# A change to a kernel

A Trainium2 kernel in Tile. Each change is traced through the code before it is run; then its result is given, and at the end why.

## The inputs

From the reference program:

~~~python
D_MODEL = 1024
BATCH = 1
SEQ = 256
DEPTH = 2
GRID_W = 64
CTX_LEN = 256
EPS = 1e-6
N_MOD = 6
MIX_WIDTH = D_MODEL
SGU_DIM = MIX_WIDTH // 4
SGU_HEADS = 4
SGU_HEAD_DIM = SGU_DIM // SGU_HEADS
SGU_CHUNK = 128
S5_DIM = MIX_WIDTH // 4
S5_GROUP = 16
S5_GROUPS = S5_DIM // S5_GROUP
S5_STATE = 64
GLA_DIM = MIX_WIDTH - SGU_DIM - S5_DIM
GLA_HEADS = 8
GLA_DV = GLA_DIM // GLA_HEADS
GLA_DK = GLA_DV // 2
GLA_KEY_DIM = GLA_HEADS * GLA_DK
GLA_RANK = 16
GLA_GATE_TEMP = 16.0
GLA_CHUNK = 64
PEER_HEADS = 8
PEER_NKEYS = 128
PEER_EXPERTS = PEER_NKEYS * PEER_NKEYS
PEER_QDIM = 256
PEER_HALF = PEER_QDIM // 2
PEER_TOPK = 16
PEER_TOKEN_BLOCK = 128
IN_SPLITS = (SGU_DIM, SGU_DIM, S5_DIM, GLA_KEY_DIM, GLA_KEY_DIM, GLA_DIM, GLA_DIM, GLA_RANK, GLA_RANK)
IN_WIDTH = sum(IN_SPLITS)
kernel_name = 'hybrid_sgu_s5_gla_peer_flow_block'
~~~

The reference program's inputs, by name, type and shape:

~~~text
x: float32 [1, 256, 1024]
c: float32 [1, 1024]
ctx: float32 [1, 256, 1024]
c_ctx: float32 [1024]
w_mod: float32 [2, 1024, 6144]
b_mod: float32 [2, 6144]
norm1_g: float32 [2, 1024]
norm2_g: float32 [2, 1024]
w_in: float32 [2, 1024, 2336]
w_out: float32 [2, 1024, 1024]
sgu_w: float32 [2, 4, 128, 128]
sgu_b: float32 [2, 4, 128]
s5_lambda_re: float32 [2, 2, 16, 64]
s5_lambda_im: float32 [2, 2, 16, 64]
s5_b_re: float32 [2, 2, 16, 64, 16]
s5_b_im: float32 [2, 2, 16, 64, 16]
s5_c_re: float32 [2, 2, 16, 16, 64]
s5_c_im: float32 [2, 2, 16, 16, 64]
s5_log_step: float32 [2, 2, 16]
s5_d: float32 [2, 256]
s5_w_glu: float32 [2, 256, 512]
gla_w_gate: float32 [2, 2, 16, 256]
gla_b_gate: float32 [2, 2, 256]
gla_norm_g: float32 [2, 512]
peer_w_query: float32 [2, 1024, 2048]
peer_sub_keys: float32 [2, 2, 8, 128, 128]
peer_expert_u: float32 [2, 16384, 1024]
peer_expert_v: float32 [2, 16384, 1024]
final_norm_g: float32 [1024]
~~~

## The kernel

This version passes the check below. Parts that the changes do not touch are left out, as marked.

~~~python
import math
from contextlib import ExitStack
from itertools import chain
import concourse.bass as bass
import concourse.tile as tile
from concourse import mybir
from concourse._compat import with_exitstack
from concourse.masks import make_identity
F32 = mybir.dt.float32
F32R = mybir.dt.float32r
F16 = mybir.dt.float16
I32 = mybir.dt.int32
U32 = mybir.dt.uint32
AF = mybir.ActivationFunctionType
OP = mybir.AluOpType
# ... lines 16 to 18 left out
EPS = 1e-6
TRP = "bank"
TAG = {"prT": "pr", "prN": "pr", "sgp": "pr", "growp": "pr", "eu1": "pr", "opp": "pr", "zp": "pr", "trp": TRP, "modp": "mod", "modc": "mod"}
BANKS = {"pr": 4, "mod": 1, "bank": 3}
# ... lines 23 to 29 stand in the diff
KEEP = 4
TOGETHER = {0: 4, 1: 3}
SPILL = {0: 22, 1: 0}
AHEAD = 2
ERAW = 5
GPS = 4
# ... lines 36 to 42 stand in the diff
    return bass.AP(tensor=ap.tensor, offset=ap.offset + off, ap=[list(ap.ap[0])] + [list(d) for d in dims])
class Kernel:
    def __init__(self, tc, ins, out, dbg=None):
        self.tc, self.nc, self.i, self.out, self.dbg = tc, tc.nc, ins, out, dbg
    def after(self, *ins):
        es = ExitStack()
        for q in ins:
            es.enter_context(self.tc.issue_after(q.ins))
        return es
    def pool(self, name, side="left", **k):
        return self.tc.tile_pool(name=name, side=side, reuse_waits="tile", **{"bufs": 1, **k})
    def show(self, name, ap):
        if self.dbg is not None:
            self.dbg(self, name, ap)
    def split(self, hi, lo, src, lo_eng=None, hi_eng=None):
        nc = self.nc
        (hi_eng or nc.scalar.copy)(hi, src)
        self.last_lo = (lo_eng or nc.vector).tensor_tensor(lo, src, hi.bitcast(F32), op=OP.subtract)
    def mm3(self, out, pairs):
        n, tot = 0, 3 * len(pairs)
        for (lh, ll), (rh, rl) in pairs:
            for a, b in ((lh, rh), (lh, rl), (ll, rh)):
                self.nc.tensor.matmul(out, a, b, start=n == 0, stop=n == tot - 1)
                n += 1
    def rstd(self, dst, ss, cnt):
        nc = self.nc
        nc.vector.tensor_scalar(dst, ss, 1.0 / cnt, EPS, op0=OP.mult, op1=OP.add)
        sh = list(dst.shape)
        nc.gpsimd.tensor_tensor(dst, dst, self.neghalf[:, 0:1].to_broadcast(sh), op=OP.pow)
    def raw(self):
        return self.mix.tile([128, 1024], F32, name="raw", bufs=3)
    def load_w(self, src, lo_eng=None):
        nc, p = self.nc, self.mix
        out = []
        for z in range(2):
            raw = self.raw()
            self.last_w = nc.sync.dma_start(raw, src[:, 1024 * z:1024 * z + 1024])
            hi = p.tile([128, 4, 256], F32R, name="whi", bufs=3)
            lo = p.tile([128, 4, 256], F32R, name="wlo", bufs=3)
            self.split(hi, lo, raw.rearrange("p (c n) -> p c n", c=4), lo_eng=lo_eng or nc.gpsimd)
            out.append((hi, lo))
        return out
    def bank(self, shape, name="bank"):
        t = self.ps.tile([128, 512], F32, name=name, tag=TAG.get(name, "bank"), bufs=BANKS[TAG.get(name, "bank")])
        n = 1
        for s in shape[1:]:
            n *= s
        v = t[:shape[0], :n]
        if len(shape) == 3:
            v = v.rearrange("p (a b) -> p a b", b=shape[2])
        elif len(shape) == 4:
            v = v.rearrange("p (a b c) -> p a b c", b=shape[2], c=shape[3])
        return v
    def setup(self):
# ... lines 97 to 102 stand in the diff
        self.tiny = p.tile([128, 1, 1, 1], F16, name="tiny")
        nc.vector.memset(self.tiny, 2.0 ** -12)
        small = p.tile([128, 3], F32, name="small")
        self.neghalf, self.eps, self.one = (small[:, k:k + 1] for k in range(3))
# ... lines 107 to 112 left out
        for d, op in ((0, OP.is_ge), (1, OP.is_le)):
            m = p.tile([128, 64], I32, name=f"mask{d}")
            nc.vector.tensor_scalar(m, dif, 0, None, op0=op)
            self.mask.append(m)
        self.eye16 = p.tile([128, 16], F32, name="eye16")
        nc.vector.tensor_reduce(self.eye16, self.ident.rearrange("p (a b) -> p b a", b=16), axis=AX.X, op=OP.add)
# ... lines 119 to 124 left out
        idr = self.ident.rearrange("p (a b) -> p b a", b=32)
# ... lines 126 to 146 left out
    def mod_gen(self, l, blocks, load, bank, pool, whole=True):
# ... lines 148 to 174 left out
    def mod_row(self, l, s, ty, pool, bufs=2, bank=None, name="gaterow"):
        nc = self.nc
        row = pool.tile([128, 1024], F32, name=name, bufs=bufs)
# ... lines 178 to 184 left out
    def norm_T(self, l, which, xs, blocks, pool, nat=None, stats=None, apart=()):
# ... lines 186 to 189 left out
        pairs = sorted({b // 2 for b in blocks})
        xs = dict(xs)
        for pr in pairs:
            bs = [b for b in blocks if b // 2 == pr]
            st = pool.tile([128, 2, 2], F32, name="nstat", bufs=2)
# ... lines 195 to 326 left out
    def s5_weights(self, l, p, ins, bank, big, piece, done):
# ... lines 328 to 334 left out
        mag = piece("mag", 0, 0)
# ... lines 336 to 385 left out
        for _ in range(3):
# ... lines 387 to 390 left out
        def turns(cur):
            tt = wide("rt", [128, 2, 2, 8, 32])
            R = [piece("R", d, 0) for d in range(2)]
# ... lines 394 to 418 left out
        for d in range(2):
# ... lines 420 to 426 left out
            bk = [bb[:, z, js, :][:, :, None, :].to_broadcast([128, 8, 8, 16]) for z in range(2)]
            for z in range(2):
# ... lines 429 to 432 left out
                EW = piece("EW", d, z)
# ... lines 434 to 443 left out
        for d in range(2):
# ... lines 445 to 448 left out
            for z in range(2):
                tt = wide("ftt", [128, 8, 9, 16])
                f = piece("FK", d, z)
                cr = bc[:, 2, js, :][:, :, None, :].to_broadcast([128, 8, 9, 16])
                ci = bc[:, 3, js, :][:, :, None, :].to_broadcast([128, 8, 9, 16])
# ... lines 454 to 458 left out
                if z == 0:
                    v.tensor_tensor(fl, fl, tl, op=OP.subtract)
                else:
                    v.scalar_tensor_tensor(fl, fl, -1.0, tl, op0=OP.mult, op1=OP.subtract)
                fk.append(f)
                yield
            kb = bank([128, 2, 128], "kbp")
# ... lines 466 to 470 left out
            for z in range(2):
                done("FK", d, z, fk[z])
# ... lines 473 to 480 left out
            v.scalar_tensor_tensor(kp[:, q, 7, :], self.eye16, dv[:, q:q + 1], kp[:, q, 7, :], op0=OP.mult, op1=OP.add)
        nc.scalar.dma_start(self.kd[l].rearrange("h p x -> p h x"), kp.rearrange("p h t c -> p h (t c)"))
        if l > 0:
# ... lines 484 to 493 stand in the diff
        v = nc.vector
        EW, FK, R, mag = (self.s5w[k] for k in ("EW", "FK", "R", "mag"))
        G4 = lambda nm: self.row([128, 2, 512], nm)
        uT = G4("uT")
        for g, b in enumerate(self.proj_T(w, 0, 512)):
            nc.scalar.copy(uT[:, g].rearrange("p (s m) -> p s m", s=8), b.rearrange("p (m s) -> p s m", s=8))
# ... lines 500 to 505 left out
        v.tensor_copy(d0, mag[:, 0, 0].rearrange("p (d j) -> p d j", d=2)[:, :, :, None].to_broadcast([128, 2, 8, 64]))
# ... lines 507 to 512 left out
        for d in range(2):
            e = []
            for z in range(2):
                b = self.bank([128, 8, 64], f"eu{d}")
                for g in range(16):
                    rhs = u2[:, g, :] if d == 0 else view(u2[:, g, 32:33], [[-32, 2], [1, 32]])
                    hf = slice(64 * (g % 2), 64 * (g % 2) + 64)
                    mm = nc.tensor.matmul(b[hf, g // 2, :], EW[:, d, z, g // 2, hf], rhs, start=True, stop=True)
                e.append(b.rearrange("p j m -> p (j m)"))
            eu.append(e)
        yield mm
        for d in range(2):
            gs, ts = G4("gs"), G4("ts")
            e = eu[d]
            Rr = R[:, d, 0, 0].rearrange("p j m -> p (j m)")
            Ri = R[:, d, 0, 1].rearrange("p j m -> p (j m)")
# ... lines 529 to 532 left out
            for z, zz in ((0, zr), (1, zi)):
                if d == 0:
                    v.tensor_tensor_scan(ts[:, z], dd, zz, 0.0, op0=OP.mult, op1=OP.add)
                else:
                    r = lambda a: view(a[:, 511:512], [[-1, 512]])
                    v.tensor_tensor_scan(r(ts[:, z]), r(dd), r(zz), 0.0, op0=OP.mult, op1=OP.add)
# ... lines 539 to 541 left out
            Rr, Ri = R[:, d, 0, 0, :, src], R[:, d, 0, 1, :, src]
            for z in range(2):
                nc.gpsimd.memset(hin[:, z, d, :, zc:zc + 1], 0.0)
                v.tensor_tensor(t[0], g[z], Rr, op=OP.mult)
                v.tensor_tensor(t[1], g[1 - z], Ri, op=OP.mult)
# ... lines 547 to 559 stand in the diff
                for odd in range(2):
                    g = 8 * q + 2 * gg + odd
                    hf = slice(64 * odd, 64 * odd + 64)
                    for n, (d, z) in enumerate(((0, 0), (0, 1), (1, 0), (1, 1))):
                        if d == 0:
                            rhs = FK[hf, 0, z, g // 2, 1:9, :].rearrange("p k c -> p (k c)")
                        else:
                            rhs = view(FK[hf, 1, z, g // 2, 8, 0:1], [[-16, 8], [1, 16]])
                        nc.tensor.matmul(bb[odd][:, gg, :], hin[hf, z, d, g // 2, :], rhs, start=n == 0, stop=False)
                for odd in range(2):
                    g = 8 * q + 2 * gg + odd
                    mm = nc.tensor.matmul(bb[odd][:, gg, :], u2[:, g, :], D[:, g, :], start=False, stop=True)
            for odd in range(2):
                src = bb[odd].rearrange("p g (t c) -> p t g c", c=16)
                dst = view(gy[:, 0, 128 * q + 16 * odd:128 * q + 16 * odd + 1], [[256, 8], [32, 4], [1, 16]])
                for h in range(2):
                    nc.scalar.activation(dst[:, 4 * h:4 * h + 4], src[:, 4 * h:4 * h + 4], AF.Gelu_apprx_tanh)
            yield mm
        self.show("gy", gy)
        n = 512 - c_out
        gyT = G4("gyT")
        for q in range(2):
            b = self.bank([128, 8, 64], "gyp")
            for t in range(8):
                nc.tensor.transpose(b[:, t, :], gy[:, t, q * 128:(q + 1) * 128], self.ident[:64, :64])
            nc.scalar.copy(gyT[:, q, :].rearrange("p (n t) -> p t n", t=8), b)
        wg = G4("wglu")
        nc.sync.dma_start(wg, self.i["s5_w_glu"][l])
        for q in range(2):
            zz = []
            for m in (q, q + 2):
                b = self.bank([128, n], f"zp{m // 2}")
                for k in range(2):
                    mm = nc.tensor.matmul(b, wg[:, k, m * 128:(m + 1) * 128], gyT[:, k, c_out:], start=k == 0, stop=k == 1)
                zz.append(b)
            sg = self.row([128, n], "s5sg")
            nc.scalar.activation(sg, zz[1], AF.Sigmoid)
            nc.vector.tensor_tensor(self.cat[:, 2 + q, c_out:], sg, zz[0], op=OP.mult)
        yield mm
    def sgu(self, l, bs_v, c_out, p):
        nc = self.nc
        nb = 4 - c_out // 128
        vg = p.tile([128, nb, 256], F32, name="sguv", tag="sguv", bufs=1)
        with self.after(*self.last_exp):
            for k, b in enumerate(bs_v):
                nc.scalar.activation(vg[:, k, :], b, AF.Gelu_apprx_tanh)
        yield
        sq = p.tile([128, nb, 256], F32, name="sgusq", bufs=1)
        nc.gpsimd.tensor_tensor(sq, vg, vg, op=OP.mult)
        st = p.tile([128, 2, nb * 4], F32, name="sgust", bufs=1)
        nc.vector.tensor_reduce(st[:, 0], sq.rearrange("p b (h d) -> p (b h) d", d=64), axis=AX.X, op=OP.add)
        self.rstd(st[:, 1], st[:, 0], 64)
        nc.vector.tensor_tensor(vg.rearrange("p b (h d) -> p (b h) d", d=64), vg.rearrange("p b (h d) -> p (b h) d", d=64),
                                st[:, 1][:, :, None].to_broadcast([128, nb * 4, 64]), op=OP.mult)
# ... lines 614 to 621 left out
        for pr in range(2):
            b = self.bank([128, nb, 128], "sgp")
            for k in range(nb):
# ... lines 625 to 628 left out
            t = p.tile([128, nb, 128], F32, name="sgut", tag="sgusq", bufs=1)
            nc.vector.tensor_tensor(t, b, bs[:, pr, :][:, None, :].to_broadcast([128, nb, 128]), op=OP.add)
            c = self.cat[:, pr, c_out:]
# ... lines 632 to 639 left out
    def evac_pos(self, dst, b, c0, scale=1.0):
# ... lines 641 to 646 left out
    def projections(self, l, c_out, sp):
        nc, i = self.nc, self.i
        n = 512 - c_out
        blocks = range(c_out // 128, 4)
        W = lambda k: self.load_w(i["w_in"][l, k])
# ... lines 652 to 686 left out
        sg = self.sgu(l, self.proj_N(W(1), blocks), c_out, sp)
        next(sg)
        yield "sv"
        yield from sg
# ... lines 691 to 700 left out
    def gate_logs(self):
        nc, v = self.nc, self.nc.vector
        self.la, e2 = [], []
        for d in range(2):
            la, e = self.row([128, 2, 512], "la"), self.row([128, 2, 512], "e")
            for g in range(2):
                b = self.bank([128, 512], "zap")
                self.za = nc.tensor.matmul(b, self.wup[:, d, g * 128:(g + 1) * 128], self.zT, start=True, stop=True)
                v.tensor_scalar(la[:, g], b, self.bup[:, d, g:g + 1], None, op0=OP.add)
            v.scalar_tensor_tensor(e, la, -1.0, la, op0=OP.mult, op1=OP.max)
            self.la.append(la), e2.append(e)
        tab = nc.scalar.preload_act_table_set("natural_log_exp_and_others")
        self.tc.keep_in_program_order(tab)
        with self.tc.issue_after(tab.ins):
            for d in range(2):
                nc.scalar.activation(e2[d], e2[d], AF.Exp, scale=-1.0)
            for d in range(2):
                nc.scalar.activation(e2[d], e2[d], AF.Ln, bias=self.one[:, 0:1])
# ... lines 719 to 743 stand in the diff
                else:
                    r = lambda a: view(a[:, 511:512], [[-1, 512]])
                    v.tensor_tensor_scan(r(bcum[:, g]), r(reset[1]), r(la[:, g]), 0.0, op0=OP.mult, op1=OP.add)
# ... lines 747 to 770 stand in the diff
                bg = bcum[:, g].rearrange("p (c s) -> p c s", s=64)[:, first_o:, :]
                v.tensor_tensor(tg, bg, bg[:, :, ref:ref + 1].to_broadcast([128, nch, 64]), op=OP.subtract)
            nc.scalar.activation(qr[:, :, o], t[:, :, o], AF.Exp, scale=S)
            v.tensor_tensor(qr[:, :, o], qr[:, :, o], qT[:, :, o], op=OP.mult)
            self.last_exp.append(nc.scalar.activation(t[:, :, o], t[:, :, o], AF.Exp, scale=-S))
            v.tensor_tensor(t[:, :, o], t[:, :, o], kT[:, :, o], op=OP.mult)
            KR.append(t), QR.append(qr)
            qe = bcum
# ... lines 779 to 786 stand in the diff
            kvb = [self.bank([128, 2, 4, 64], f"kvp{c2}") for c2 in range(2)]
            kn, dec = KN[d], DEC[d]
            for g in range(2):
                for c in range(8):
                    rs = slice(64 * (c % 2), 64 * (c % 2) + 64)
                    for hh in range(4):
                        h = 4 * g + hh
# ... lines 794 to 800 stand in the diff
                for a, c in zip(order[1:-1], order[2:]):
                    v.scalar_tensor_tensor(sin[:, g, c, :], sin[:, g, a, :], dec[:, 8 * g + a:8 * g + a + 1],
                                           kvb[a % 2][:, g, a // 2, :], op0=OP.mult, op1=OP.add)
            SIN.append((sin, order[0]))
            yield mm
            kr, qr = KR[d], QR[d]
            for hh in range(4):
                b = self.bank([128, 8, 64], f"scp{hh % 2}").rearrange("p (g k) t -> p g k t", g=2)
                hs = slice(32 * hh, 32 * hh + 32)
                for g in range(2):
                    for blk in range(b0, 4):
                        for c2 in range(2):
                            ps = slice(blk * 128 + c2 * 64, blk * 128 + c2 * 64 + 64)
                            mm = nc.tensor.matmul(b[64 * c2:64 * c2 + 64, g, blk, :], kr[hs, g, ps], qr[hs, g, ps],
                                             start=True, stop=True, tile_position=(32 * hh, 64 * c2))
                mk = self.mask[d][:, None, :].to_broadcast([128, 4 - b0, 64])
                if d == 0:
                    for g in range(2):
                        v.copy_predicated(at[:, hh, g, b0:], mk, b[:, g, b0:])
                else:
                    t1 = self.row([128, 2, 4, 64], "at1")
# ... lines 822 to 824 left out
                    nc.gpsimd.tensor_tensor(at[:, hh, :, b0:], at[:, hh, :, b0:], t1[:, :, b0:], op=OP.add)
            yield mm
        self.show("at", at)
        with self.after(*self.last_exp):
# ... lines 829 to 835 stand in the diff
            two = [diag[(2 * n + d) % 4] for d in range(2)]
            for d, (sin, c0) in enumerate(SIN):
                ks = [k for k in range(2) if pair[k] != c0]
                src = sin[:, :, pair[0]:pair[1] + 1:2, :][:, :, ks[0]:ks[-1] + 1, :]
                for hh in range(4):
                    hs = slice(32 * hh, 32 * hh + 32)
                    (nc.scalar.copy, v.tensor_copy)[hh % 2](two[d][hs, :, ks[0]:ks[-1] + 1, 64 * hh:64 * hh + 64], src[hs])
            ob = self.bank([128, 512], "opp")
            for k, c in enumerate(pair):
                rs = slice(64 * (c % 2), 64 * (c % 2) + 64)
                for g in range(2):
                    ops = [(slice(256 * g, 256 * g + 256), QE[d][:, g, 64 * c:64 * c + 64], two[d][:, g, k, :], (0, 64 * k))
                           for d in range(2) if c != SIN[d][1]]
                    for hh in range(4):
                        hs = slice(64 * (4 * g + hh), 64 * (4 * g + hh) + 64)
                        ops.append((hs, at[rs, hh, g, c // 2, :], vn[rs, c // 2, hs], (64 * (c % 2), 64 * k)))
                    for z, (cs, a, r, tp) in enumerate(ops):
                        mm = nc.tensor.matmul(ob[64 * k:64 * k + 64, cs], a, r, start=z == 0, stop=z == len(ops) - 1,
                                              tile_position=tp)
            for _ in range(FILL[0] * (2 if first_o else 1)):
                next(self.fill, None)
# ... lines 857 to 863 stand in the diff
            if n % 2 == 0:
                tb = [self.bank([128, 2, 256], "otp") for _ in range(2)]
            for m in range(4):
                t_ = tb[m // 2][:, m % 2].rearrange("p (q s t) -> p q s t", s=2, t=64)[:, :, pair[0] % 2]
                nc.tensor.transpose(t_, on[:, 0, 2 * m:2 * m + 2, :].rearrange("p h d -> p (h d)"), self.ident)
            if n % 2 == 1:
                for m in range(4):
                    c_, t_, gain = self.cat[:, 4 + m], tb[m // 2][:, m % 2], self.gng[:, m:m + 1]
# ... lines 872 to 877 left out
            yield mm
    def row(self, shape, name):
        return self.rowp.tile(shape, F32, name=name, tag="row", bufs=4)
    def behind(self, mm, gen, n, force=False):
        with self.after(*([mm] if force and mm is not None else [])):
            for _ in range(n):
                next(gen, None)
    def mixer(self, l):
        nc, i = self.nc, self.i
        full = l < DEPTH - 1
        c_out = 0 if full else 256
        n = 512 - c_out
        blocks = range(c_out // 128, 4)
        with ExitStack() as es:
            self.mix = es.enter_context(self.pool(f"mix{l}"))
            self.ps = es.enter_context(self.pool(f"psm{l}", bufs=8, space=PSUM))
            with self.pool(f"s5_{l}", side="right") as self.s5:
                place = self.s5_store()
                kp = es.enter_context(self.pool(f"kz{l}"))
# ... lines 897 to 899 left out
                with self.pool(f"nrm{l}") as norm_pool:
                    self.fill = self.mod_gen(l, range(4, 10), self.mod_load, self.bank, self.mix)
                    if l == 0:
                        with self.pool(f"s5t{l}", side="right") as s5t:
                            mg = self.mod_gen(l, (0, 2, 1, 3), self.mod_load, self.bank, self.mix)
                            self.extra = norm_pool
                            ins = self.s5_loads(l, s5t)
                            for _ in range(4):
                                next(mg)
                            for b in range(4):
                                self.xk[b] = self.row([128, 1024], f"x{b}")
                                nc.sync.dma_start(self.xk[b], self.xd[b])
                            sw = self.s5_weights(l, s5t, ins, self.bank, 4, place, lambda *a: None)
                            while next(sw) != "turns":
                                pass
                            for _ in mg:
# ... lines 916 to 918 left out
                            with self.after(*self.last_norm):
                                for _ in sw:
# ... lines 921 to 924 left out
                cp = es.enter_context(self.pool(f"cat{l}"))
                self.qT = cp.tile([128, 2, 512], F32, name="qT")
                self.cat = cp.tile([128, 8, 512], F32, name="cat")
# ... lines 928 to 930 left out
                sp = es.enter_context(self.pool(f"sgu{l}"))
                with self.pool(f"s5r{l}", side="right") as self.s5r:
                    with self.after(*([self.last_mod] if l == 0 else [])):
                        w2 = self.load_w(i["w_in"][l, 2])
                    if l > 0:
# ... lines 936 to 949 stand in the diff
                self.h2n = self.selp.tile([128, 1024], F32, name="h2n")
            with self.pool(f"res{l}", side="right") as rp:
                xs = {}
                w0 = self.load_w(i["w_out"][l, 0])
                for b in blocks:
                    xs[b] = self.row([128, 1024], f"xr{b}")
                    nc.sync.dma_start(xs[b], self.xd[b])
                gr = {ty: self.mod_row(l, 2, ty, rp) for ty in sorted({b // 2 for b in blocks})}
                cT = (self.hp.tile([128, 8, 512], F32R, name="hTh", bufs=1),
                      self.hp.tile([128, 8, 512], F32R, name="hTl", bufs=1))
                for c in range(0, 8, 2):
                    s = (slice(None), slice(c, c + 2), slice(c_out, 512))
                    self.split(cT[0][s], cT[1][s], self.cat[s])
                self.hT = cT
                ss = rp.tile([128, 4, 4], F32, name="ss")
                for k in range(4):
                    for _ in range(FILL[1]):
                        next(self.fill, None)
                    cs = slice(256 * k, 256 * k + 256)
                    for b, pb in zip(blocks, self.proj_N(w0 if k == 0 else self.load_w(i["w_out"][l, k]), blocks)):
# ... lines 970 to 973 left out
                for b in blocks:
                    nc.scalar.dma_start(self.xscr[b], xs[b])
                self.xd = {**self.xd, **{b: self.xscr[b] for b in blocks}}
                self.show("x1", xs[2])
                self.norm_T(l, 1, xs, blocks, rp, nat=self.gathered[l], stats=ss, apart=blocks)
            self.tvp = self.es_tv.enter_context(self.pool(f"tv{l}", side="right"))
            with self.pool(f"qk{l}", side="right") as qp:
                self.query(l, qp, c_out)
    def topk_head(self, b, h, s, p):
        v = self.nc.vector
        tv, ti, tp, po = self.tk[b]
# ... lines 985 to 993 left out
        for o, a0, na, n in ((0, 0, 4, 16), (64, 4, 12, 4)):
            v.tensor_tensor(cf[:, o:o + na * n].rearrange("p (a b) -> p a b", b=n),
                            tv[:, 2 * h, a0:a0 + na][:, :, None].to_broadcast([128, na, n]),
                            tv[:, 2 * h + 1, 0:n][:, None, :].to_broadcast([128, na, n]), op=OP.add)
        a, bb = tp[:, h, 0:8], tp[:, h, 8:16]
        v.max(a, cf)
        v.max_index(po[:, h, 0:8], a, cf)
        v.match_replace(cf, a, cf, NEG)
        v.max(bb, cf)
        v.max_index(po[:, h, 8:16], bb, cf)
    def pick(self, b, p, nb=2):
        nc = self.nc
        v = nc.vector
        tv, ti, tp, po = self.tk[b]
        w = p.tile([128, 3, 128], F32, name="wsel", bufs=nb)
        e = p.tile([128, 8, 16], F32, name="esel", bufs=nb)
        st = p.tile([128, 8], F32, name="ssel", bufs=nb)
        v.tensor_tensor(e, tp, tp[:, :, 0:1].to_broadcast([128, 8, 16]), op=OP.subtract)
        nc.scalar.activation(e, e, AF.Exp)
        v.tensor_reduce(st, e, axis=AX.X, op=OP.add)
        v.reciprocal(st, st)
        v.tensor_tensor(w[:, 2].rearrange("p (h k) -> p h k", k=16), e, st[:, :, None].to_broadcast([128, 8, 16]),
                        op=OP.mult)
        tf = p.tile([128, 16, 16], F32, name="tif", bufs=nb)
        v.tensor_copy(tf, ti)
        pos = po.rearrange("p h k -> p (h k)")
        ab = p.tile([128, 2, 128], U32, name="psel", bufs=nb)
        t = p.tile([128, 2, 128], U32, name="qsel", bufs=nb)
        late, a1 = t[:, 0], t[:, 1]
        v.tensor_scalar(late, pos, 6, None, op0=OP.logical_shift_right)
        v.tensor_scalar(ab[:, 0], pos, 4, None, op0=OP.logical_shift_right)
        v.tensor_scalar(a1, pos, 2, None, op0=OP.logical_shift_right)
        v.tensor_scalar(a1, a1, 12, None, op0=OP.subtract)
        v.copy_predicated(ab[:, 0], late, a1)
        v.tensor_scalar(late, late, -12, 15, op0=OP.mult, op1=OP.add)
        v.tensor_tensor(ab[:, 1], pos, late, op=OP.bitwise_and)
        for g in range(2):
            r = p.tile([128, 8, 16, 8], F32, name="keyr", bufs=nb)
            part = lambda o: view(tf[:, g, o:o + 1], [[32, 8], [0, 16], [1, 8]])
            nc.scalar.copy(r, part(0))
            for bit in (3, 2, 1, 0):
                n = 1 << bit
                m = p.tile([128, 8, 16], U32, name="bsel", bufs=4)
                v.tensor_scalar(m.rearrange("p h k -> p (h k)"), ab[:, g], n, None, op0=OP.bitwise_and)
                dst = r[:, :, :, 0:n] if n > 1 else w[:, g].rearrange("p (h k) -> p h k", k=16)[:, :, :, None]
                if n == 1:
                    v.tensor_copy(dst, r[:, :, :, 0:1])
                v.copy_predicated(dst, m[:, :, :, None].to_broadcast([128, 8, 16, n]), part(8) if n == 8 else r[:, :, :, n:2 * n])
        return w
    def query(self, l, p, c_out):
        nc, i = self.nc, self.i
        n = 512 - c_out
        blocks = list(range(c_out // 128, 4))
        keys = p.tile([128, 16, 128], F32, name="keys")
        nc.sync.dma_start(keys, i["keysT"][l])
        self.tk = {}
        for b in blocks:
            pool = self.selp if b == self.gathered[l] else self.tvp
            self.tk[b] = (pool.tile([128, 16, 16], F32, name=f"tv{b}"), pool.tile([128, 16, 16], U32, name=f"ti{b}"),
                          pool.tile([128, 8, 16], F32, name=f"tp{b}"), pool.tile([128, 8, 16], U32, name=f"po{b}"))
        for h in range(8):
            qT = p.tile([128, 2, n], F32, name="qTq", bufs=2)
            for g, b in enumerate(self.proj_T(self.load_w(i["w_query"][l, h]), c_out, n)):
                nc.scalar.copy(qT[:, g], b)
            for b in blocks:
                sb = self.bank([128, 2, 128], "sp")
                cs = slice(b * 128 - c_out, b * 128 - c_out + 128)
# ... lines 1061 to 1063 left out
                nc.scalar.copy(s, sb)
                if b == self.gathered[l]:
                    nc.scalar.dma_start(self.s0[h], s.rearrange("p g k -> p (g k)"))
                    continue
                self.topk_head(b, h, s, p)
    def gates(self, l, blocks, p, ps):
        nc = self.nc
        gd = self.dp.tile([4 * len(blocks), 128, NI1 * 32], F32, name=f"gd{l}", bufs=1)
        sels = {}
        with self.pool(f"selx{l}", side="right") as sp:
            for b in blocks:
                w = self.pick(b, sp)
                tb = ps.tile([128, 3, 128], F32, name="selp", tag="gps", bufs=GPS)
                for z in range(3):
                    nc.tensor.transpose(tb[:, z], w[:, z], self.ident)
                sels[b] = self.selp.tile([128, 4, 128, 2], F16, name=f"sel{b}", bufs=1)
                g = sp.tile([128, 2, 128], F32, name="gsel", bufs=2)
                nc.scalar.copy(sels[b][:, 0:2], tb[:, 0:2, :, None].to_broadcast([128, 2, 128, 2]))
                nc.scalar.mul(g[:, 0], tb[:, 2], 2.0 ** 14)
                nc.vector.tensor_copy(sels[b][:, 2], g[:, 0, :, None].to_broadcast([128, 128, 2]))
                nc.vector.tensor_tensor(g[:, 1], g[:, 0], sels[b][:, 2, :, 0], op=OP.subtract)
                nc.vector.tensor_scalar(sels[b][:, 3], g[:, 1, :, None].to_broadcast([128, 128, 2]), 2.0 ** 12, None,
                                        op0=OP.mult)
        self.es_tv.close()
        self.gt0 = self.selp.tile([128, 4 * len(blocks), 4, 32], F32, name="gt0")
        with self.pool(f"gate{l}", side="right") as p:
            for k, b in enumerate(blocks):
                sel = sels[b]
                for tg in range(4):
                    st = p.tile([128, NI1, 32], F32, name="gst", bufs=2)
                    for q in range(32 // OHT):
                        t = 32 * tg + OHT * q
                        ts = (128, OHT, 64, 2)
                        io = self.iota.rearrange("p (a b) -> p a b", b=2)[:, None].to_broadcast(ts)
                        at = lambda z: sel[:, z, t:t + OHT][:, :, None].to_broadcast(ts)
                        one = lambda nm: p.tile([128, OHT, 64, 2], F16, name=nm, bufs=OHB)
                        o2, o2s, oh, ol = one("oh2"), one("oh2s"), one("oh1h"), one("oh1l")
                        nc.vector.tensor_tensor(o2, io, at(1), op=OP.is_equal)
# ... lines 1102 to 1106 left out
                        else:
                            nc.gpsimd.tensor_tensor(o2s, o2, self.tiny.to_broadcast(ts), op=OP.mult)
                        nc.vector.tensor_tensor(ol, io, at(0), op=OP.is_equal)
                        nc.vector.tensor_tensor(oh, ol, at(2), op=OP.mult)
                        nc.vector.tensor_tensor(ol, ol, at(3), op=OP.mult)
                        flat = lambda a, z: a[:, z].rearrange("p a b -> p (a b)")
                        for z0 in range(0, OHT, 4):
# ... lines 1114 to 1118 left out
                            nc.scalar.mul(st[:, :, o:o + 4], pb.rearrange("p t i -> p i t"), 2.0 ** -14)
                    nc.gpsimd.tensor_copy(self.gt0[:, 4 * k + tg], st[:, 0:4, :])
                    nc.scalar.dma_start(gd[4 * k + tg], st.rearrange("p i t -> p (i t)"))
        return gd
    def gather_gen(self, l, b, es):
        nc, i = self.nc, self.i
        v = nc.vector
        with self.pool(f"selg{l}", side="right") as sp:
            for h in range(8):
                s = sp.tile([128, 2, 128], F32, name="s", bufs=2)
                nc.sync.dma_start(s.rearrange("p g k -> p (g k)"), self.s0[h])
                self.topk_head(b, h, s, sp)
                yield 4
            w = self.pick(b, sp, 1)
            gate = self.selp.tile([128, 128], F32, name="ggate")
            idx = self.selp.tile([128, 128], I32, name="gidx")
            v.tensor_copy(gate, w[:, 2])
            t = sp.tile([128, 128], F32, name="gix")
            v.tensor_scalar(t, w[:, 0], 128.0, float(l * 16384), op0=OP.mult, op1=OP.add)
            v.tensor_tensor(idx, t, w[:, 1], op=OP.add)
        yield 10
        p = es.enter_context(self.pool(f"gat{l}", side="right"))
# ... lines 1141 to 1143 left out
        def gather(src, j):
            r = self.row([128, 1024], "grow")
# ... lines 1146 to 1169 left out
    def peer(self, l, dense):
        nc, i = self.nc, self.i
        nb = len(dense)
# ... lines 1173 to 1176 left out
        with ExitStack() as es:
            p = es.enter_context(self.pool(f"peer{l}"))
            acts_a = es.enter_context(self.pool(f"acta{l}"))
            es_b = es.enter_context(ExitStack())
# ... lines 1181 to 1183 left out
            pu_ = es.enter_context(self.pool(f"psu{l}", space=PSUM))
            with self.pool(f"psg{l}", space=PSUM) as gp:
                gd = self.gates(l, dense, p, gp)
            pa = es.enter_context(self.pool(f"psa{l}", space=PSUM))
            p2 = es.enter_context(self.pool(f"peerv{l}", side="right"))
            acc = [[pa.tile([128, 512], F32, name=f"acc{b}{h}", bufs=1) for h in range(2)] for b in range(nb)]
            acts, gt, rows, todo, left = {}, {}, {}, [], []
            def stream(src, nm, lo_eng):
                raw = p.tile([128, 1024], F32, name="eraw", bufs=ERAW)
                nc.sync.dma_start(raw, src)
                hi = p.tile([128, 1024], F32R, name=nm + "hi", bufs=2)
                lo = p.tile([128, 1024], F32R, name=nm + "lo", bufs=2)
                self.split(hi, lo, raw, lo_eng=lo_eng)
                return hi, lo
            def U(e):
                hi, lo = stream(i["ut"][l, e], "u", nc.gpsimd)
                self.u_lo = self.last_lo
                pu = pu_.tile([128, nt], F32, name="pu", bufs=2)
                hs = lambda t, c: t[:, c, c0:c0 + nt]
                self.mm3(pu, [((hi[:, c * 128:(c + 1) * 128], lo[:, c * 128:(c + 1) * 128]), (hs(hh, c), hs(hl, c)))
                              for c in range(8)])
                if e < 4 * per:
                    if e % per == 0:
                        rows[0] = self.row([128, per, nt], "actr")
                    acts[e] = rows[0][:, e % per]
                elif e < 4 * per + spill:
                    acts[e] = p.tile([128, nt], F32, name="aout", bufs=2)
                elif e < lead - KEEP:
                    acts[e] = acts_b.tile([128, nt], F32, name="act", bufs=lead - KEEP - 4 * per - spill)
                else:
                    acts[e] = acts_a.tile([128, nt], F32, name="act", bufs=KEEP + 1)
                nc.scalar.activation(acts[e], pu, AF.Gelu_apprx_tanh)
                if 0 <= e - 4 * per < spill:
                    away[e] = self.dp.tile([128, nt], F32, name=f"act{l}_{e}")
                    nc.scalar.dma_start(away[e], acts.pop(e))
            def back(e):
                if e in away:
                    acts[e] = p.tile([128, nt], F32, name="ain", bufs=AHEAD + 1)
                    nc.sync.dma_start(acts[e], away[e])
            def V(e):
                if e == 0:
                    gt[0] = self.gt0
                elif e % 4 == 0:
                    gt[0] = p2.tile([128, 4 * nb, 4, 32], F32, name="gt", bufs=2)
# ... lines 1228 to 1231 left out
                a = acts.pop(e)
# ... lines 1233 to 1235 left out
                nc.scalar.copy(w[:, 0], a)
                self.v_lo = nc.vector.tensor_tensor(w[:, 1], a, w[:, 0].bitcast(F32), op=OP.subtract)
                todo.append((e, hi, lo, w))
                if 0 < late < TOGETHER[l]:
                    return
                for b in range(nb):
                    bs = slice(128 * b, 128 * b + 128)
                    for e_, hi, lo, w in todo:
                        for z, (wk, r) in enumerate(((0, hi), (0, lo), (1, hi))):
# ... lines 1245 to 1257 left out
                t = pu_.tile([128, 512], F32, name="pu", bufs=2)
# ... lines 1259 to 1267 left out
            def side():
# ... lines 1269 to 1305 left out
            for k, b in enumerate(sorted(out)):
# ... lines 1307 to 1309 left out
                st = ep.tile([128, 2], F32, name="fst", bufs=2) if last else self.xst[:, b]
# ... lines 1311 to 1334 left out
                return p.tile([128, 16], F32, name="mag", bufs=1)
            return p.tile([128, *shapes[nm]], F32, name=nm + "st", tag="wide", bufs=4)
# ... lines 1337 to 1345 left out
        for (nm, d, z), t in self.s5d.items():
# ... lines 1347 to 1384 left out
    def tiles(w, ncol=256):
# ... lines 1386 to 1418 left out
def kernel(**inputs):
# ... lines 1420 to 1423 left out
    ins = {k[3:-5]: nc.dram_tensor(k, v.shape, mybir.dt.from_np(v.dtype), kind="ExternalInput").ap()
# ... lines 1425 to 1430 left out
~~~

## The check

Each version is built for the chip and then run in the instruction-level simulator with its race detector on. The run must end, and the outputs must be finite and agree with the reference within bounds. A version can fail by a data race, a semaphore race, a deadlock, NaN or inf, wrong values, a read of memory that it has not written, or a refusal by the build. The simulator fills memory that was never written with NaN and refuses most reads of bytes that still belong to an earlier tile. Tile gives a tile its slot at its first write; tiles of one tag take their slots in the order in which the code first writes them, while other ready work may be reordered; a deadlock over slots is found when the kernel is built.

## Change 1, to the kernel above

~~~diff
--- before.py
+++ after.py
@@ -23,7 +23,7 @@
 MRAW = 2
 EXTRA = 4
 FILL = (2, 1)
-PLAN = {"s5": ((3, 1, 0, 0, 0),) * 2, "gla": ((3, 1, 0, 0, 1, 1, 1),) * 2}
+PLAN = {"s5": ((4, 0, 1, 0, 0, 0),)*2, "gla": ((1, 1, 1, 1, 1, 1),)*2}
 DEPTH = 2
 NI1 = 128
 LEAD = {0: 40, 1: 42}
@@ -36,7 +36,6 @@
 OHT = 8
 OHB = 3
 OSC = "avp"
-T4 = 7
 RATE = 2.4
 NEG = -3.0e38
 def view(ap, dims, off=0):
@@ -97,6 +96,9 @@
         nc, p = self.nc, self.cp
         self.ident = p.tile([128, 128], F32, name="ident")
         make_identity(nc, self.ident)
+        self.reset = p.tile([128, 520], F16, name="reset")
+        nc.gpsimd.memset(self.reset, 1.0)
+        nc.gpsimd.memset(self.reset[:, 0:513:64], 0.0)
         self.iota = p.tile([128, 128], F16, name="iota")
         nc.gpsimd.iota(self.iota, pattern=[[1, 128]], base=0, channel_multiplier=0,
                        allow_small_or_imprecise_dtypes=True)
@@ -484,10 +486,10 @@
             yield from turns(cur)
     def s5_store(self):
         p = self.s5
-        self.s5w = {"EW": p.tile([128, 2, 2, 8, 128], F32, name="EW", tag="X16"),
+        self.s5w = {"mag": p.tile([128, 1, 1, 16], F32, name="mag"),
                     "FK": p.tile([128, 2, 2, 8, 9, 16], F32, name="FK"),
-                    "R": p.tile([128, 2, 1, 2, 8, 64], F32, name="R"),
-                    "mag": p.tile([128, 1, 1, 16], F32, name="mag")}
+                    "EW": p.tile([128, 2, 2, 8, 128], F32, name="EW"),
+                    "R": p.tile([128, 2, 1, 2, 8, 64], F32, name="R")}
         return lambda nm, d, z: self.s5w[nm][:, d, z]
     def s5_run(self, l, w, c_out):
         nc, p = self.nc, self.s5r
@@ -547,13 +549,14 @@
                 for a, b_, o in ((0, 63, 1),) if d == 0 else ((0, 32, 32), (32, 63, 0)):
                     v.tensor_tensor(hin[:, z, d, :, o:o + b_ - a], t[0][:, :, a:b_], t[1][:, :, a:b_],
                                     op=OP.subtract if z else OP.add)
+        yield mm
         D = self.cat[:, 4:8].rearrange("p a t -> p (a t)").rearrange("p (g c) -> p g c", c=128)
         kdf = self.kd[l].rearrange("h p x -> (h p) x")
         for s in range(8):
             src = bass.AP(tensor=kdf.tensor, offset=kdf.offset + (7 - s) * 16, ap=[[240, 16], [3840, 16], [1, 128]])
             (nc.sync, nc.scalar)[s % 2].dma_start(D[16 * s:16 * s + 16], src)
         self.show("hin", hin)
-        gy = self.s5.tile([64, 8, 256], F32, name="gy", tag="X16")
+        gy = self.cat[0:64, 0:4].rearrange("p a t -> p (a t)").rearrange("p (t c) -> p t c", c=256)
         for q in range(2):
             bb = [self.bank([64, 4, 128], f"yp{z}") for z in range(2)]
             for gg in range(4):
@@ -719,25 +722,25 @@
         for d in range(2):
             v.scalar_tensor_tensor(self.la[d], self.la[d], 0.0, e2[d], op0=OP.min, op1=OP.subtract)
     def gla(self, l, c_out):
-        nc, p = self.nc, self.gp
+        nc = self.nc
         v = nc.vector
         qT, kT, zT, vn = self.qT, self.kT, self.zT, self.vn
         first_o = c_out // 64
         o = slice(c_out, 512)
         S = 1.0 / 16.0
-        rs_ = p.tile([128, 520], F32, name="reset")
-        nc.gpsimd.memset(rs_, 1.0)
-        nc.gpsimd.memset(rs_[:, 0:513:64], 0.0)
-        reset = (rs_[:, 0:512], rs_[:, 1:513])
-        row = lambda nm: self.row([128, 2, 512], nm)
-        keep = lambda nm: p.tile([128, 2, 512], F32, name=nm, tag="T4", bufs=T4)
+        reset = (self.reset[:, 0:512], self.reset[:, 1:513])
+        sp = self.s5
+        ab = sp.tile([128, 4, 2, 512], F32, name="bk", tag="EW")
+        bcums, kts = (ab[:, 0], ab[:, 1]), (ab[:, 2], ab[:, 3])
+        kq = sp.tile([128, 2, 2, 512], F32, name="kq", tag="R")
+        krs = (kq[:, 0], self.row([128, 2, 512], "kr"))
+        qrs = (kq[:, 1], self.row([128, 2, 512], "qr"))
+        decs = [sp.tile([128, 16], F32, name=f"dec{d}") for d in range(2)]
+        osts = [sp.tile([128, 2, 8], F32, name=f"ost{k}") for k in range(4)]
         QE, QR, KR, KN, DEC, SIN = [], [], [], [], [], []
         self.last_exp = []
-        mm = self.za
-        yield mm
         for d in range(2):
-            la = self.la[d]
-            bcum = keep("bcum")
+            la, bcum = self.la[d], bcums[d]
             for g in range(2):
                 if d == 0:
                     v.tensor_tensor_scan(bcum[:, g], reset[0], la[:, g], 0.0, op0=OP.mult, op1=OP.add)
@@ -747,24 +750,13 @@
             bv = bcum.rearrange("p g (c s) -> p (g c) s", s=64)
             last, ref = (63, 32) if d == 0 else (0, 31)
             bl = bv[:, :, last:last + 1]
-            dec = p.tile([128, 16], F32, name="dec", bufs=2)
-            nc.scalar.activation(dec[:, :, None], bl, AF.Exp, scale=S)
-            DEC.append(dec)
-            kt = row("kt")
+            nc.scalar.activation(decs[d][:, :, None], bl, AF.Exp, scale=S)
+            DEC.append(decs[d])
+            kt = kts[d]
             v.tensor_tensor(kt.rearrange("p g (c s) -> p (g c) s", s=64), bl.to_broadcast([128, 16, 64]), bv, op=OP.subtract)
             nc.scalar.activation(kt, kt, AF.Exp, scale=S)
             nc.gpsimd.tensor_tensor(kt, kt, kT, op=OP.mult)
-            kn = p.tile([128, 4, 256], F32, name="ktn", bufs=2)
-            KN.append(kn)
-            for hb in range(2):
-                b = self.bank([128, 2, 256], "ktp")
-                for k in range(2):
-                    for g in range(2):
-                        mm = nc.tensor.transpose(b[:, k, g * 128:(g + 1) * 128],
-                                            kt[:, g, (2 * hb + k) * 128:(2 * hb + k + 1) * 128], self.ident)
-                nc.scalar.copy(kn[:, 2 * hb:2 * hb + 2, :], b)
-            yield mm
-            t, qr = keep("kr"), keep("qr")
+            t, qr = krs[d], qrs[d]
             nch = 8 - first_o
             for g in range(2):
                 tg = t[:, g].rearrange("p (c s) -> p c s", s=64)[:, first_o:, :]
@@ -779,8 +771,21 @@
             self.last_exp.append(nc.scalar.activation(qe[:, :, o], bcum[:, :, o], AF.Exp, scale=S))
             nc.gpsimd.tensor_tensor(qe[:, :, o], qe[:, :, o], qT[:, :, o], op=OP.mult)
             QE.append(qe)
+        yield self.za
+        p = self.gp
+        big = sp.tile([128, 8 + 4 + 4, 256], F32, name="ak", tag="FK")
+        at = big[:, 0:8].rearrange("p (a b c) d -> p a b (c d)", a=4, b=2).rearrange("p a b (c d) -> p a b c d", d=64)
+        for d in range(2):
+            kt, kn = kts[d], big[:, 8 + 4 * d:12 + 4 * d]
+            KN.append(kn)
+            for hb in range(2):
+                b = self.bank([128, 2, 256], "ktp")
+                for k in range(2):
+                    for g in range(2):
+                        mm = nc.tensor.transpose(b[:, k, g * 128:(g + 1) * 128],
+                                            kt[:, g, (2 * hb + k) * 128:(2 * hb + k + 1) * 128], self.ident)
+                nc.scalar.copy(kn[:, 2 * hb:2 * hb + 2, :], b)
             yield mm
-        at = p.tile([128, 4, 2, 4, 64], F32, name="at", bufs=1)
         nc.gpsimd.memset(at, 0.0)
         b0 = first_o // 2
         for d in range(2):
@@ -794,7 +799,7 @@
                         mm = nc.tensor.matmul(kvb[c % 2][32 * hh:32 * hh + 32, g, c // 2, :], kn[rs, c // 2, h * 32:h * 32 + 32],
                                          vn[rs, c // 2, h * 64:h * 64 + 64], start=True, stop=True,
                                          tile_position=(64 * (c % 2), 32 * hh))
-            sin = p.tile([128, 2, 8, 64], F32, name="sin", bufs=2)
+            sin = kts[d].rearrange("p g (c s) -> p g c s", s=64)
             order = list(range(8)) if d == 0 else [3, 2, 1, 0, 7, 6, 5, 4]
             for g in range(2):
                 v.tensor_copy(sin[:, g, order[1], :], kvb[order[0] % 2][:, g, order[0] // 2, :])
@@ -829,7 +834,8 @@
             for q in range(2):
                 sl = (slice(None), slice(4 + 2 * q, 6 + 2 * q), o)
                 nc.scalar.activation(self.cat[sl], self.cat[sl], AF.Silu)
-        diag = [p.tile([128, 2, 2, 256], F32, name="sin2", tag="T4", bufs=T4) for _ in range(4)]
+        two = sp.tile([128, 2, 2, 2, 256], F32, name="sin2", tag="R")
+        diag = [two[:, 0], two[:, 1]] + [p.tile([128, 2, 2, 256], F32, name="sin2", bufs=2) for _ in range(2)]
         for t in diag:
             nc.gpsimd.memset(t, 0.0)
         for n, pair in enumerate(((0, 2), (1, 3), (4, 6), (5, 7))[first_o // 2:]):
@@ -857,7 +863,7 @@
             on = self.row([128, 2, 8, 64], "on")
             nc.scalar.activation(on[:, 1], ob.rearrange("p (h d) -> p h d", d=64), AF.Square)
             nc.scalar.copy(on[:, 0], ob.rearrange("p (h d) -> p h d", d=64))
-            st = p.tile([128, 2, 8], F32, name="ost", bufs=2)
+            st = osts[n]
             v.tensor_reduce(st[:, 0], on[:, 1], axis=AX.X, op=OP.add)
             self.rstd(st[:, 1], st[:, 0], 64)
             v.tensor_tensor(on[:, 0], on[:, 0], st[:, 1][:, :, None].to_broadcast([128, 8, 64]), op=OP.mult)
@@ -936,14 +942,17 @@
                         self.s5_fetch(("mag",))
                     run = self.s5_run(l, w2, c_out)
                     proj = self.projections(l, c_out, sp)
+                    gla = self.gla(l, c_out)
                     for k, mm in enumerate(run):
+                        if k == 2:
+                            next(gla)
                         self.behind(mm, proj, PLAN["s5"][l][k])
                         if l > 0 and k == 0:
                             with self.after(self.last_w):
                                 self.s5_fetch(("EW", "FK", "R"))
-            with self.pool(f"gla{l}", side="right") as self.gp:
-                for k, mm in enumerate(self.gla(l, c_out)):
-                    self.behind(mm, proj, PLAN["gla"][l][k] if k < len(PLAN["gla"][l]) else 0)
+                with self.pool(f"gla{l}", side="right") as self.gp:
+                    for k, mm in enumerate(gla):
+                        self.behind(mm, proj, PLAN["gla"][l][k] if k < len(PLAN["gla"][l]) else 0)
             self.show("cat", self.cat)
             self.selp = self.es_sel.enter_context(self.pool(f"sel{l}", side="right"))
             if self.gathered[l] is not None:
~~~

### Trace

1. The hunks in order.
 - `PLAN`: s5 gets 6 entries, gla 6; both plans give 11 projection steps in all, as before.
 - `T4` goes.
 - `setup`: a persistent F16 `reset`, 1040 bytes per partition.
 - `s5_store`: `EW` loses tag `X16`, and the tiles are reordered.
 - `s5_run`: one more yield after `hin`; `gy` moves to `cat[0:64, 0:4]`.
 - `gla` front: `bk` on tag `EW`, `kq` on tag `R`, two `row` tiles for direction 1, `decs`, `osts`; no PSUM before `yield self.za`.
 - `gla` middle: `ak` on tag `FK` holds `at` and both `kn`; `sin` lives in `kts[d]`.
 - `diag`: two halves on tag `R`, two tiles in `gp`; `st` becomes `osts[n]`.
 - `mixer`: `next(gla)` at k == 2; the gla pool opens inside the s5 pool.

2. Plan and yields. The printed yields of `s5_run` are: after the `eu` matmuls, the new one, one per q, the last. That is 5. At l = 1, `EW` is fetched at k == 0 and read by the `eu` matmuls, so one yield lies in the left-out lines before them. That makes 6, matching the 6 entries. So k == 1 follows the `EW` reads, k == 2 follows the `R` reads, k == 3 and 4 are the q trips, and k == 5 is the end.

3. Do the names read by `next(gla)` exist? Four projection steps run at k == 0. Before the change also, 3 + 1 = 4 steps preceded gla's first read of `self.za` and `self.vn`. So `gate_logs` has run by then, and it contains no yield, so `la` is complete. Whether `kT` and `qT` are filled by step 4 lies in lines 652 to 686, left out. Whether step 5, which now runs before D and `gy` are written, touches `cat` is also left out.

4. Shared tags. `name="sgusq"` without a tag is shared by `tag="sgusq"`, so the default tag is the name. `EW` is 2·2·8·128·4 = 16384 bytes and `bk` 4·2·512·4 = 16384. `R` and `kq` are 8192 each, as is the later `sin2`. `FK` is 2·2·8·9·16·4 = 18432 and `ak` 16·256·4 = 16384. All fit. `bk` is first written after the last `EW` read, `kq` after the last `R` read, and `ak` after the q trips have read `FK`. The second `R` tile, `two`, comes after the scores have read `kq`. These close.

5. Views. `big[:, 0:8]` splits as a=4, b=2, c=1 with 256 = 4·64, giving `[128,4,2,4,64]` for `at`. `kn` takes 8:12 and 12:16. `sin` rewrites `kts[d]` only after that direction's transposes have read it; Tile orders the WAR. `gy` is 4·512 = 2048 = 8·256 elements on 64 partitions. `cat[:, 2 + q]` is written after the `gyT` transposes read `gy`. `reset[:, 1:513]` starts at byte 2, legal for a 2-byte dtype by the element-alignment rule of the Trainium skill's SBUF page. `osts` has 4 entries and `n` reaches at most 3.

6. The `row` tag: 4 slots, served in order of first write. Is there room at the end of `s5_run`? In `next(gla)`, d = 0 uses `kq`, while d = 1 writes `krs[1]` and `qrs[1]`, both `row` tiles. `la` and `e` die there. `kr` and `qr` live until the score matmuls `kr[hs, g, ps], qr[hs, g, ps]` at d = 1. From k == 2 on, two of the four slots are therefore held.

 Next in order come `gyT` (slot 3) and `wglu` (slot 4), both read by the matmuls of q = 0 and q = 1. Then `sg = self.row([128, n], "s5sg")` is a fifth. Its sigmoid must wait for one of the four.

7. Can `gyT` or `wglu` be released without `sg`? Banks: the name is `f"zp{m // 2}"`, so `zp0` or `zp1`. `TAG` holds only `"zp"`, so both fall to tag `bank`, with 3 slots. At q = 0, m = 0 takes A and m = 2 takes B. At q = 1, m = 1 takes C, and m = 3 needs a fourth, so A or B must be freed.
 - B is read by `nc.scalar.activation(sg, zz[1], AF.Sigmoid)`, which waits for the slot of `sg`.
 - A is read by the `tensor_tensor` that also reads `sg`.

 So the m = 3 matmuls wait on `sg`, and `gyT` and `wglu`, which those matmuls read, cannot be freed first.

8. Can `kr` or `qr` be released instead? Their last readers write `scp0` and `scp1`, again tag `bank`, first written after the `zp` banks in code order. Before them come `ktp` and `kvp` on the same tag. None can take a slot ahead of the waiting m = 3 bank. So those readers wait on m = 3 as well. The ring is closed: `sg` → row slot → {m = 3 matmuls, or scores behind m = 3's bank} → A or B → `sg`.

9. The passing code also counts five: `la[0]`, `la[1]`, `gyT`, `wglu`, `s5sg`. Why is that no ring there? The last readers of `la` are the scans into `bcum`, on the vector engine, writing SBUF tiles of tag `T4`. They use no PSUM and no `row` slot, so other ready work may run them ahead and free two rows. In the changed code the readers of the held rows are matmuls on tag `bank`, in a fixed slot order, and that escape is gone.

10. Does layer or size matter? For l = 1, n is 256, but each `bank` call still takes a whole slot, and each `row` call a slot. The ring is already present in l = 0. An unseen extra row or bank user could only tighten it.

11. Remaining places. The front has no bank use, so its exps cannot wait on PSUM, and `sgu`'s `after(*self.last_exp)` gets a full list. SBUF growth from gla sitting beside s5 cannot be totalled from the printed lines, but `T4`, `kn`, `sin` and `at` left that pool.

12. Weighing. The unseen contents of projection steps 4 and 5 are possible faults only. The slot ring of steps 6 to 8 follows from printed lines on every schedule and would be met at the build, before any value is computed. The forecast is a deadlock over the `row` and `bank` slots at `s5sg`.

Verdict before the run: it deadlocks (chance of passing: 12 in 100).

### Result

The version deadlocked.

~~~text
DeadlockException: Deadlock detected!
Tile sin2_2268 (needed by I-2271, InstMemset from kernel.py::840) is waiting for a slot of tag 'R' of pool 's5_0' (bufs=1); all of that tag's slots are held by kq_1263.
Tile s5sg_1553 (needed by I-1554, InstActivation from kernel.py::599) is waiting for a slot of tag 'row' of pool 'row' (bufs=4); all of that tag's slots are held by gyT_1524, kr_1264, qr_1265, wglu_1545.
Tile zp1_1559 (needed by I-1560, InstMatmult from kernel.py::596) is waiting for a slot of tag 'bank' of pool 'psm0' (bufs=3); all of that tag's slots are held by zp0_1547, zp0_1556, zp1_1550.
Tile whi_2775 (needed by I-2777, InstTensorCopy from kernel.py::58) is waiting for a slot of tag 'whi' (without tag= or offset=, a tile's tag is its name) of pool 'mix0' (bufs=3); all of that tag's slots are held by whi_2570, whi_2576, whi_2769.
Tile raw_3049 (needed by I-3050, InstDMACopy from kernel.py::78) is waiting for a slot of tag 'raw' (without tag= or offset=, a tile's tag is its name) of pool 'mix0' (bufs=3); all of that tag's slots are held by raw_2773, raw_2905, raw_2911.
If the tiles on a line above must be live at the same time, raise bufs= for their tag or give some of them another tag.
  line 1436, in kernel: with tile.TileContext(nc, schedule_with_timeline_sim=True) as tc:
~~~

## Trying a fix

Steps 6 to 8 found this ring: `s5sg_1553` waits on `row` behind `gyT_1524`, `kr_1264`, `qr_1265` and `wglu_1545`, while `zp1_1559` waits on `bank` behind `zp0_1547`, `zp0_1556` and `zp1_1550`. The sigmoid needs a destination outside `row`; its own slice of `cat` supplies one.

~~~diff
--- before.py
+++ after.py
@@ -596,7 +596,7 @@
                     mm = nc.tensor.matmul(b, wg[:, k, m * 128:(m + 1) * 128], gyT[:, k, c_out:], start=k == 0, stop=k == 1)
                 zz.append(b)
-            sg = self.row([128, n], "s5sg")
+            sg = self.cat[:, 2 + q, c_out:]
             nc.scalar.activation(sg, zz[1], AF.Sigmoid)
-            nc.vector.tensor_tensor(self.cat[:, 2 + q, c_out:], sg, zz[0], op=OP.mult)
+            nc.vector.tensor_tensor(sg, sg, zz[0], op=OP.mult)
         yield mm
     def sgu(self, l, bs_v, c_out, p):
~~~

Without a `row` slot to wait for, the sigmoid and the product at q = 0 free `zp1` and `zp0`, so m = 3 can run and release `gyT` and `wglu`. No space is added, and `gy` is already read by the transposes that feed `gyT`. The in-place product is elementwise. The remaining risk is a hidden fault: projection step 5 overlapping `gy` or `D` in `cat`, or another slot ring. This probably passes. Chance of passing: 77 in 100.

The patched version passed the check.

The run confirms that the `row` and `bank` ring was the fault, and it showed none of the named risks: step 5 against `gy` or `D`, or another ring. It does not prove each hunk alone, and the patched version was not run on a chip. The patch cures the fault and gives up no part of the change. The sigmoid's new wait for the reads of `gy` adds nothing, since it already depended on them through `gyT`.

## Why change 1 failed

The deciding rule is Tile's, as the check states it: tiles of one tag are first written in code order, so a waiting tile also holds back the later ones. Before the change, the held rows were those of `la`, whose scans need neither a PSUM bank nor a `row` slot. The waits on `R`, `whi` and `raw` are likely consequences, as they went with the same patch.

On a chip. The build stops while the instructions are being ordered, so no program exists and nothing reaches a chip.

The trace in hindsight. The forecast was right, and steps 6 to 8 decided it. Step 6 has one false phrase: "`la` and `e` die there". The last read of `e` is earlier, in the final `scalar_tensor_tensor` of `gate_logs`; in `gla` only `la` is read. The count of four held slots is unaffected. Step 4 calls `two` the second `R` tile, but it is the third on that tag, after `R` itself and `kq`. Step 11 is false in saying that the front's exps cannot wait on PSUM: the front takes no bank, but its exps read `bcum`, which is scanned from `la`, and `gate_logs` fills `la` from the `zap` banks. They need no `zp` bank and none behind it, so the ring is unaffected. Step 2's sixth yield rested on a left-out line, and steps 3 and 11 left `kT`, `qT`, projection step 5 and the SBUF total open. The failing run ended at the build and could not settle `kT`, `qT` or projection step 5. The patched version passed with `gy` in `cat` and with gla beside s5, so both hold under the check.

To carry over. When work is moved earlier and its tiles stay live across a later section, count that section's slots of the shared tag. Then check whether the readers that would free the early tiles need a slot of any tag, in PSUM or SBUF, which the section itself holds or waits for.
